# A change to a kernel

A Trainium2 kernel in raw Bass. Each change is traced through the code before it is run; then its result is given, and at the end why.

## The inputs

From the reference program:

~~~python
D_MODEL = 1024
BATCH = 1
SEQ = 256
DEPTH = 2
N_EVEN = (DEPTH + 1) // 2
N_ODD = DEPTH // 2
A_WIDTH = D_MODEL // 2
A_GROUP = 128
A_GROUPS = A_WIDTH // A_GROUP
A_CHUNK = 128
LN_EPS = 1e-5
B_WIDTH = D_MODEL // 2
B_HEAD = 64
B_HEADS = B_WIDTH // B_HEAD
LORA_W = 64
LORA_A = 64
LORA_G = 128
GN_EPS = 64e-5
SHIFT_W = 3 * B_WIDTH + LORA_W + LORA_A + LORA_G
EVEN_IN = 2 * A_WIDTH + SHIFT_W
C_HEAD = 64
C_HEADS = D_MODEL // C_HEAD
C_PATTERNS = ((128, 1), (512, 4), (2048, 16))
Q_BLOCK = 128
NEG_INF = -1e30
D_FF = 2816
CONV_WIDTH = 3
RMS_EPS = 1e-6
N_EVEN_2 = (DEPTH + 1) // 2
N_ODD_2 = DEPTH // 2
N_SUB = 3
FFN_RES = 0.5
D_FF_2 = ((8 * D_MODEL // 3 + 127) // 128) * 128
POOL_WINDOWS = (2, 4, 8, 16)
POOL_GROUPS = len(POOL_WINDOWS)
POOL_DIM = D_MODEL // 2
POOL_GROUP_DIM = POOL_DIM // POOL_GROUPS
D_SSM = D_MODEL
SSD_HEADDIM = 64
SSD_HEADS = D_SSM // SSD_HEADDIM
SSD_GROUPS = 2
D_STATE = 128
CONV_K = 4
CONV_DIM = D_SSM + 2 * SSD_GROUPS * D_STATE
def setup_inputs(seed=0):
    out = dict(first_inputs(seed))
    for name, value in second_inputs(seed + 1).items():
        if name != "x":
            out[name + "_2"] = value
    for name, value in third_inputs(seed + 2).items():
        if name != "x":
            out[name + "_3"] = value
    return out
def setup_inputs(seed=0):
    import zlib
    import numpy as np
    out = dict(_drawn_inputs(seed))
    spreads = {}
    factors = {'ev_ln_g': 5.213,
     'ev_ln_b': 4.75,
     'ev_b_s': 3.521,
     'ev_w2': 6.523,
     'ev_a0': 2.914,
     'ev_k_k': 8.0,
     'ev_k_a': 6.025,
     'ev_gn_g': 6.441,
     'ev_gn_b': 5.47,
     'od_norm': 8.0,
     'pool_scale_2': 5.388,
     'ssd_conv_b_2': 6.823,
     'ssd_d_2': 6.97,
     'ssd_norm_g_2': 3.486,
     'mla_q_norm_g_2': 8.0,
     'mla_kv_norm_g_2': 7.605,
     'gla_out_norm_3': 3.205,
     'conv_b_3': 4.033}
    for name, (base, spread) in spreads.items():
        noise = np.random.default_rng([zlib.crc32(name.encode()), seed]).standard_normal(out[name].shape)
        drawn = base * np.exp(spread * noise) if base else spread * noise
        out[name] = jnp.asarray(drawn.astype(out[name].dtype))
    for name, factor in factors.items():
        out[name] = (out[name] * factor).astype(out[name].dtype)
    return out
~~~

## The kernel

This version passes the check below. Parts that the changes do not touch are left out, as marked.

~~~python
from contextlib import ExitStack
import numpy as np
import concourse.bass as bass
from concourse import mybir
F32 = mybir.dt.float32
F32R = mybir.dt.float32r
I32 = mybir.dt.int32
ALU = mybir.AluOpType
ACT = mybir.ActivationFunctionType
P = 128
T = 256
NCH = T // P
D = 1024
KD = D // P
DFF = 2816
KF = DFF // P
TILES = 16
UNIT = TILES * P
SLOTS = 3
HALF_E = float(np.exp(-0.5))
STREAM = [
# ... lines 22 to 29 left out
UNITS = 0
# ... lines 31 to 99 left out
class Steps:
# ... lines 101 to 107 left out
    def at(self, name):
        return self.known[name] if self.known is not None else 1
def three_blocks(nc, dram, out, counts):
    S = Steps(counts)
    stack = ExitStack()
    with stack:
        def sb(name, shape, dt=F32):
            return stack.enter_context(nc.sbuf_tensor(name, shape, dt))
        def sem(name):
            return stack.enter_context(nc.semaphore(name))
        ring = sb("ring", [P, SLOTS, UNIT])
        w_hi = sb("w_hi", [P, SLOTS, UNIT], F32R)
        w_lo = sb("w_lo", [P, SLOTS, UNIT], F32R)
        x = sb("x", [P, KD, T])
        h_hi = sb("h_hi", [P, KD, T], F32R)
# ... lines 123 to 129 stand in the diff
        const = sb("const", [P, NCONST])
        mod = sb("mod", [P, 144])
        modg = sb("modg", [P, 48])
        modr = sb("modr", [P, 48])
        mixed_size = 21504
        with ExitStack() as over:
            g_hi = over.enter_context(nc.sbuf_tensor("g_hi", [P, KF, T], F32R))
            g_lo = over.enter_context(nc.sbuf_tensor("g_lo", [P, KF, T], F32R))
            zs = over.enter_context(nc.sbuf_tensor("zs", [P, 2, 2, T], F32))
            acc = over.enter_context(nc.sbuf_tensor("acc", [P, 2, 2, T], F32))
            sil = over.enter_context(nc.sbuf_tensor("sil", [P, 2, T], F32))
            gf = over.enter_context(nc.sbuf_tensor("gf", [P, 2, T], F32))
        with ExitStack() as over:
            over.enter_context(nc.sbuf_tensor("below", [P, mixed_size - 8 * T], F32))
            e_hi = over.enter_context(nc.sbuf_tensor("e_hi", [P, 4, T], F32R))
            e_lo = over.enter_context(nc.sbuf_tensor("e_lo", [P, 4, T], F32R))
        mix = sb("mix", [P, mixed_size])
        ps = [stack.enter_context(nc.psum_tensor(f"ps{i}", [P, 512], F32)) for i in range(8)]
        w_full = [sem(f"w_full{i}") for i in range(SLOTS)]
        hi_ready, unit_done = sem("hi_ready"), sem("unit_done")
        lo_ready = [sem(f"lo_ready{i}") for i in range(SLOTS)]
# ... lines 151 to 159 left out
        def after(name):
            return steps[name.split(":")[0]], S.at(name)
        def step(name):
            S.mark(name)
            return steps[name.split(":")[0]], 1
# ... lines 165 to 182 left out
        ones, ident, blk64, tri = C("ones"), C("ident"), C("blk64"), C("tri", 256)
        eps_at = {e: const[:, CCOL["eps"] + j:CCOL["eps"] + j + 1] for e, j in EPS_COL.items()}
        order = [n for n, _, _ in STREAM]
# ... lines 186 to 189 left out
        for name in order:
# ... lines 191 to 193 left out
        def hi(act, n, i=0):
            if not isinstance(i, int) or n < UNITS:
# ... lines 196 to 198 left out
                act.activation(w_hi[:, n % SLOTS], ring[:, n % SLOTS], ACT.Copy).then_inc(hi_ready, 1)
        def lo(dve, n, i=0):
            if not isinstance(i, int) or n < UNITS:
# ... lines 202 to 207 stand in the diff
            return pe.matmul(o, w[1], a_hi, start=False, stop=last, **kw)
        def a_unit(pe, n, bank, i=0, blocks=2, ks=KD, parts=None):
# ... lines 210 to 228 stand in the diff
                for k in range(ks):
                    c = (2 * k + b) * P
                    done = product(pe, ps[bank][:, b * T:(b + 1) * T], (w_hi[:, s, c:c + P], w_lo[:, s, c:c + P]),
                                   h_hi[:, k], h_lo[:, k], k == 0, k == ks - 1)
            done.then_inc(unit_done, 1)
        def a_unit_by_token(pe, n, bank):
            pe.wait_ge(lo_ready[n % SLOTS], n // SLOTS + 1)
            s = n % SLOTS
            for c in range(NCH):
                o = ps[bank][:, c * T:(c + 1) * T]
                for k in range(KD):
                    t = slice(c * P, (c + 1) * P)
                    wh, wl = w_hi[:, s, k * T:(k + 1) * T], w_lo[:, s, k * T:(k + 1) * T]
# ... lines 242 to 245 left out
        def b_unit(pe, n, i, a_hi, a_lo, first, last, tag=None):
            pe.wait_ge(lo_ready[n % SLOTS], n // SLOTS + 1 + i)
# ... lines 248 to 251 left out
            for kk, b in tiles:
                c = (8 * kk + b) * P
                done = product(pe, ps[2 + b // 2][:, (b % 2) * T:(b % 2 + 1) * T],
                               (w_hi[:, s, c:c + P], w_lo[:, s, c:c + P]), a_hi(kk), a_lo(kk),
                               first and kk == 0 and b % 2 == 0, last and kk == 1 and b % 2 == 1,
                               skip_group_check=True)
# ... lines 258 to 260 left out
        def norm_act(act, tag, src, kb, size, eps, ready, shift=None, dst=0, split=True, between=None):
            norm_act_squares(act, tag, src, kb, eps, ready, dst)
            if between:
                between()
            norm_act_root(act, tag, size, eps)
            if split:
                norm_act_parts(act, tag, kb, shift, dst)
        def norm_act_squares(act, tag, src, kb, eps, ready, dst=0):
            act.activation(root[:, 2:3], eps_at[eps], ACT.Sqrt)
            for q in range(kb // 2):
                for w in ready(q):
                    act.wait_ge(*w)
                act.activation(hf[:, dst + 2 * q:dst + 2 * q + 2], src[:, 2 * q:2 * q + 2],
# ... lines 274 to 280 stand in the diff
                act.wait_ge(*after(f"dve:{tag}.h{k}"))
                src, dest = hf[:, dst + k], h_hi[:, dst + k]
                done = act.activation(dest, src, ACT.Copy) if shift is None else \
                    act.activation(dest, src, ACT.Identity, bias=shift(k))
                done.then_inc(*step(f"act:{tag}.hi{k}"))
# ... lines 286 to 317 stand in the diff
                                         scalar=gain(k), in1=rstd_over, op0=ALU.mult,
                                         op1=ALU.mult).then_inc(*step(f"dve:{tag}.h{k}"))
            for q in range(kb // 2 if split else 0):
                dve.wait_ge(*after(f"act:{tag}.hi{2 * q + 1}"))
                k = dst + 2 * q
                if shift is None:
                    done = dve.tensor_tensor(h_lo[:, k:k + 2], hf[:, k:k + 2], h_hi[:, k:k + 2], ALU.subtract)
                else:
                    for j in range(2):
# ... lines 327 to 334 stand in the diff
                                             x[:, 2 * q:2 * q + 2], ALU.add)
                else:
                    for b in range(2):
                        done = dve.scalar_tensor_tensor(out=x[:, 2 * q + b], in0=ps[2 + q][:, b * T:(b + 1) * T],
# ... lines 339 to 344 stand in the diff
                    pe.wait_ge(*after(waits[l]))
                far = 2 * l >= KD
                end = l == count[name] - 1
# ... lines 348 to 353 stand in the diff
        def b_stage_dve(dve, name, owed=0):
            for l in range(count[name] - owed):
                lo(dve, BASE[name] + l + SLOTS)
        def groups(eng, name, first, number, body):
# ... lines 358 to 361 left out
            turns = (number - peel) // 3
            if turns > 1:
                with eng.Fori(0, turns, 1) as i:
                    for j in range(3):
                        body(b + first + peel + j, i)
                peel += 3 * turns
            for l in range(first + peel, first + number):
                body(b + l, 0)
        def a_stage_pe(pe, name, parts, ch, by_token=0, half_last=False, ks=KD, before={}):
# ... lines 371 to 412 left out
        MODS = {"ffn0": 0, "ffn1": 1, "ffn2": 2, "ffn3": 3}
        FFN_TURNS = 9
# ... lines 415 to 417 left out
        def mod_dve(dve, f, j, i):
            dve.wait_ge(m_full[j], 16 * (FFN_TURNS * f + 1) + i * 16)
            for b in range(2):
                done = dve.tensor_tensor_reduce(out=m_ring[:, j, b], in0=m_ring[:, j, b], in1=m_cs, scale=1.0, scalar=0.0,
                                                op0=ALU.mult, op1=ALU.add, accum_out=m_sum[:, 2 * j + b:2 * j + b + 1])
            done.then_inc(m_done, 1)
            if j == 1:
                dve.wait_ge(m_done, 2 * FFN_TURNS * f + 2 + i * 2)
                dve.tensor_tensor(mod[:, bass.ds(36 * f + i * 4, 4)], m_sum[:],
                                  vec[:, bass.ds(VCOL["mod_b_2"] + 36 * f + i * 4, 4)], ALU.add).then_inc(m_part, 1)
                dve.wait_ge(m_part, FFN_TURNS * f + 1 + i)
# ... lines 429 to 435 left out
            dve.wait_ge(*after(f"dve:mod{l}"))
        def ffn_order(eng, name, up, down):
            b = BASE[name]
            up(0, b, 0), up(1, b + 1, 0)
            up(2, b + 2, 0), up(3, b + 3, 0), down(0, b + 4, 0)
            turns = FFN_TURNS - (name == order[-1])
            with eng.Fori(0, turns, 1) as i:
                up(4, b + 5, i), up(5, b + 6, i), down(1, b + 7, i)
            for j in range(turns + 2, 11):
                up(2 * j, b + 3 * j - 1, 0), up(2 * j + 1, b + 3 * j, 0), down(j - 1, b + 3 * j + 1, 0)
            down(10, b + 32, 0)
        def ffn_pe(pe, name, parts):
            f = int(name[3:])
            conv = name in conv_ffns
            def up(m, n, i):
# ... lines 451 to 455 left out
                a_unit(pe, n, m % 2, i, parts=parts if m == 0 else None)
# ... lines 457 to 462 left out
        def ffn_act(act, name):
            f = int(name[3:])
            conv = name in conv_ffns
            def up(m, n, i):
                e = m % 2
                act.wait_ge(unit_done, n + 1 + i * 3)
                if conv:
# ... lines 470 to 473 left out
                    for half in range(2):
                        done = act.activation(acc[:, e, half], ps[e][:, half * T:(half + 1) * T], ACT.Identity,
                                              scale=vat("fcw" + name[3:], 88 + 22 * half + m + i * 2),
# ... lines 477 to 487 left out
                dst = g_hi[:, m] if isinstance(i, int) else g_hi[:, m + 2 * i]
                act.activation(dst, gf[:, e], ACT.Copy).then_inc(ghi_done, 1)
# ... lines 490 to 498 left out
        def ffn_dve(dve, name):
            f = int(name[3:])
            conv = name in conv_ffns
            def up(m, n, i):
                e = m % 2
                if conv:
# ... lines 505 to 507 left out
                    for half in range(2):
                        dve.scalar_tensor_tensor(out=acc[:, e, half, 1:T], in0=zs[:, e, half, 0:T - 1],
                                                 scalar=vat("fcw" + name[3:], 44 + 22 * half + m + i * 2),
                                                 in1=acc[:, e, half, 1:T], op0=ALU.mult,
                                                 op1=ALU.add).then_inc(taps_done, 1)
                    for half in range(2):
                        dve.wait_ge(taps_done, k + half + 1 + i * 8)
                        dve.scalar_tensor_tensor(out=acc[:, e, half, 2:T], in0=zs[:, e, half, 0:T - 2],
                                                 scalar=vat("fcw" + name[3:], 22 * half + m + i * 2),
                                                 in1=acc[:, e, half, 2:T], op0=ALU.mult,
                                                 op1=ALU.add).then_inc(taps_done, 1)
                if m % 2 == 0:
                    lo(dve, n + SLOTS, i)
                dve.wait_ge(silu_done, 22 * f + m + 1 + i * 2)
                if 22 * f + m >= 2:
                    dve.wait_ge(glo_done, 22 * f + m - 1 + i * 2)
                if conv:
# ... lines 525 to 531 stand in the diff
            def down(j, n, i):
                if j == 0 and name in ("ffn0", "ffn3"):
                    dve.wait_ge(*after(f"act:{name}.c"))
                if j == 10 and name in ("ffn1", "ffn3"):
                    mod_gains(dve, MODS[name] // 2)
            ffn_order(dve, name, up, down)
        def ffn_pool(pool, name):
            f = int(name[3:])
            def up(m, n, i):
                pool.wait_ge(ghi_done, 22 * f + m + 1 + i * 2)
# ... lines 542 to 547 stand in the diff
        EB, EW = 5632, 9216
        ev_raw = carve(0, 22, T)
        ORDER = (12, 13, 4, 5, 6, 7, 0, 1, 2, 3, 8, 9, 10, 11)
# ... lines 551 to 794 left out
        def head_over(pe, tag, first):
# ... lines 796 to 801 left out
            done.then_inc(*step(f"pe:{tag}over"))
# ... lines 803 to 819 left out
        def ev_act_early(act):
            raw, pm = ev_raw, ev_pm
            for l in range(EV_UNITS):
# ... lines 823 to 826 left out
                if 3 <= l < 10:
                    act.wait_ge(z_free, zbase["ev_in"] + l)
                    for b in ORDER[2 * l - 6:2 * l - 4]:
                        act.activation(pm[:, b], raw[:, raw_of[b]], ACT.Copy, scale=omu[:, b:b + 1]).then_inc(*step(f"act:ev.p{b}"))
# ... lines 831 to 841 left out
                if l == 6:
                    act.wait_ge(*after("dve:ev.kk0"))
                    act.wait_ge(unit_done, BASE["ev_in"] + 1)
                    act.activation(hf[:, 0:4], ev_kk, ACT.Square).then_inc(*step("act:ev.kksq"))
# ... lines 846 to 853 left out
                if l == 8:
                    act.wait_ge(*after("dve:ev.kkm"))
                    act.activation(hroot[:, 0], hroot[:, 0], ACT.Sqrt).then_inc(*step("act:ev.kkr"))
                    act.wait_ge(*after("pe:ev.cum"))
                    act.wait_ge(*after("dve:ev.p9"))
                    for b in range(4):
                        done = act.activation(ev_e1[:, b].rearrange("p c e t -> p (c e t)"), ps[3 + b][:], ACT.Exp,
                                              scale=-HALF_E)
# ... lines 862 to 865 left out
                if l == 10:
                    act.wait_ge(*after("pe:ev.f"))
                    act.activation(ev_f, ps[7][:, 0:4], ACT.Exp, scale=-HALF_E).then_inc(*step("act:ev.f"))
# ... lines 869 to 872 left out
        def ev_act(act):
# ... lines 874 to 902 left out
            act.activation(hf[:, 0:4], ev_oc, ACT.Square).then_inc(*step("act:ev.osq"))
# ... lines 904 to 910 left out
        def ev_dve_early(dve):
            raw, pm = ev_raw, ev_pm
            for l in range(EV_UNITS):
# ... lines 914 to 923 left out
                if l == 5:
# ... lines 925 to 929 left out
                    dve.reciprocal(rstd[:], rms[:]).then_inc(*step("dve:ev.lrstd"))
                    dve.wait_ge(*after("dve:ev.lrstd"))
                    dve.tensor_tensor(ev_xc, ev_xc, by_block(rstd[:], 4), ALU.mult).then_inc(*step("dve:ev.v1"))
# ... lines 933 to 937 left out
                if l == 7:
# ... lines 939 to 943 left out
                    dve.tensor_tensor(pm[:, 4:8], pm[:, 4:8], hf[:, 4:8], ALU.mult).then_inc(*step("dve:ev.k"))
                if l == 8:
# ... lines 946 to 954 left out
                    dve.reciprocal(hroot[:, 1], hroot[:, 0]).then_inc(*step("dve:ev.krs"))
# ... lines 956 to 968 left out
        def ev_dve(dve):
# ... lines 970 to 988 left out
            dve.tensor_tensor(h_lo[:, 0:4], ev_ya, h_hi[:, 0:4], ALU.subtract).then_inc(*step("dve:ev.yalo"))
            for m in range(16):
# ... lines 991 to 996 left out
                dve.tensor_tensor(ev_m4[m // 8][:, m % 8].rearrange("p (f e) t -> p f e t", f=2),
                                  bank(6 + m % 2, 2, 2, P), tri2.unsqueeze(1).broadcast_to([P, 2, 2, P]), ALU.mult).then_inc(*step(f"dve:ev.m4_{m}"))
# ... lines 999 to 1045 left out
            dve.reciprocal(hroot[:, 1], hroot[:, 0]).then_inc(*step("dve:ev.ors"))
# ... lines 1047 to 1059 left out
            for j in range(2):
                dve.wait_ge(*after(f"act:ev.ybhi{j}"))
                dve.tensor_tensor(h_lo[:, 4 + 2 * j:6 + 2 * j], ev_yb[:, 2 * j:2 * j + 2], h_hi[:, 4 + 2 * j:6 + 2 * j],
                                  ALU.subtract).then_inc(*step(f"dve:ev.yblo{j}"))
# ... lines 1064 to 1071 left out
        norm_of = {
# ... lines 1073 to 1088 left out
        last_unit = dict(ffn_last)
        for a, b in (("ev", "ev_out"), ("dil", "od_out"), ("ssd", "ab_out"), ("mla", "mla_o"), ("gla", "mix_out")):
            if b in BASE:
                last_unit[a] = BASE[b] + count[b] - 1
# ... lines 1093 to 1100 left out
        def ev_all_pe(pe):
            ev_pe_early(pe)
            ev_pe(pe)
            b_stage_pe(pe, "ev_out", ["dve:ev.yalo", None, "dve:ev.yblo0", "dve:ev.yblo1"], "ev")
        def ev_all_act(act):
            ev_act_early(act)
            ev_act(act)
            b_stage_act(act, "ev_out", owed=1)
# ... lines 1109 to 1115 stand in the diff
            return ps[i % 4][:, 0:P], ps[i % 4][:, P:3 * P]
        def att_pe(pe, a):
# ... lines 1118 to 1120 left out
            for k in range(n + 3):
                if k < n:
# ... lines 1123 to 1127 left out
                    for j in range(last + 1):
                        for c in range(NCH):
                            for e, h in enumerate(pair):
                                q, key = terms[e][j]
                                done = pe.matmul(scores_of(h)[c], q[:, c * P:(c + 1) * P], key[:, 0:(c + 1) * P],
                                                 start=j == 0 and c == 0, stop=j == last, skip_group_check=True)
                    done.then_inc(*step(f"pe:{t}.s{k}"))
                m = k - 3
                if m >= 0:
                    pe.wait_ge(*after(f"act:{t}.pt{m}"))
                    if m % 2 == 0 and m >= 4:
                        pe.wait_ge(*after(f"dve:{t}.lo{m // 2 - 2}"))
# ... lines 1140 to 1159 left out
        def att_act(act, a):
            t, n = a["tag"], a["heads"] // 2
            for k in range(1, n + 4):
# ... lines 1163 to 1180 left out
                if m >= 0 and m % 2 == 1:
                    j = m // 2
                    act.wait_ge(*after(f"pe:{t}.o{m}"))
                    act.activation(h_hi[:, 2 * j:2 * j + 2], bank(6 + j % 2, 2, T), ACT.Copy).then_inc(*step(f"act:{t}.hi{j}"))
        def att_dve(dve, a):
            t, n = a["tag"], a["heads"] // 2
            for k in range(n + 3):
                if k < n:
# ... lines 1189 to 1191 left out
                    for h in (2 * k, 2 * k + 1):
                        for c in range(NCH):
                            done = dve.tensor_tensor_reduce(out=att_rows(a, h, c), in0=scores_of(h)[c], in1=a["bias"](h, c),
                                                            scale=1.0, scalar=-3e38, op0=ALU.add, op1=ALU.max,
# ... lines 1196 to 1201 left out
                if 0 <= m < n:
                    pair = slice(2 * m, 2 * m + 2)
                    dve.wait_ge(*after(f"act:{t}.e{m}"))
                    dve.reciprocal(a["st"][:, 3, pair], a["st"][:, 2, pair]).then_inc(*step(f"dve:{t}.r{m}"))
# ... lines 1206 to 1212 left out
                if m >= 0 and m % 2 == 1:
                    j = m // 2
                    dve.wait_ge(*after(f"act:{t}.hi{j}"))
                    dve.tensor_tensor(h_lo[:, 2 * j:2 * j + 2], bank(6 + j % 2, 2, T), h_hi[:, 2 * j:2 * j + 2],
                                      ALU.subtract).then_inc(*step(f"dve:{t}.lo{j}"))
# ... lines 1218 to 1227 left out
        dil = {
            "tag": "dil.att", "heads": 16, "scale": 0.125,
# ... lines 1230 to 1234 left out
        def dil_pe(pe):
# ... lines 1236 to 1238 left out
            b_stage_pe(pe, "od_out", att_parts(dil), "dil")
        def dil_act(act):
# ... lines 1241 to 1243 left out
            b_stage_act(act, "od_out", owed=1)
        def dil_dve(dve):
# ... lines 1246 to 1252 stand in the diff
        ml_k = carve(5632, 8, T)
        ml_v = carve(7680, NCH, D)
# ... lines 1255 to 1260 left out
        mla = {
            "tag": "mla.att", "heads": 16, "scale": float(1 / np.sqrt(96)),
# ... lines 1263 to 1269 left out
        def mla_pe(pe):
            for l in range(5):
                if l >= 3:
                    pe.wait_ge(z_free, zbase["mla_in"] + l - 2)
# ... lines 1274 to 1282 stand in the diff
                src = ml_in[:, 8] if j == 4 else ml_q[:, 8 + j]
                done = pe.matmul(bank(2 + j // 2, 2, T)[:, j % 2], ml_rot, src, start=True, stop=True)
            done.then_inc(*step("pe:mla.rot"))
            for w in ("act:mla.kv.hi1", "dve:mla.kv.lo0"):
                pe.wait_ge(*after(w))
            n = BASE["ukv"]
            pe.wait_ge(lo_ready[n % SLOTS], n // SLOTS + 1)
            for c in range(NCH):
                for half in range(2):
                    o = ps[6 * c + half][:]
                    for kk in range(2):
                        t = slice(c * P, (c + 1) * P)
                        e = kk * D + half * 512
                        wh, wl = w_hi[:, n % SLOTS, e:e + 512], w_lo[:, n % SLOTS, e:e + 512]
# ... lines 1297 to 1304 left out
        def mla_act(act):
# ... lines 1306 to 1319 left out
            act.wait_ge(*after("dve:mla.q.rstd"))
# ... lines 1321 to 1325 left out
            act.activation(ml_cos, ml_ang, ACT.Sin, scale=0.5).then_inc(*step("act:mla.sin"))
            act.wait_ge(unit_done, BASE["ukv"] + 1)
            for c in range(NCH):
                for half in range(2):
                    done = act.activation(ml_v[:, c, 512 * half:512 * half + 512], ps[6 * c + half][:], ACT.Copy)
# ... lines 1331 to 1335 left out
            for j in range(2):
                hi(act, BASE["ukv"] + j + SLOTS)
            att_act(act, mla)
            b_stage_act(act, "mla_o", owed=1)
        def mla_dve(dve):
            for l in range(3):
                lo(dve, BASE["mla_in"] + l + SLOTS)
            norm_dve_root(dve, "mla.q")
# ... lines 1344 to 1350 stand in the diff
            dve.wait_ge(*after("dve:mla.pos"))
            dve.tensor_scalar(ml_ang, ml_turn, ml_invf, None, ALU.mult).then_inc(*step("dve:mla.a0"))
# ... lines 1353 to 1355 left out
            dve.tensor_scalar(ml_turn, ml_turn, MAGIC, None, ALU.subtract).then_inc(*step("dve:mla.t1"))
# ... lines 1357 to 1363 left out
            norm_dve_parts(dve, "mla.kv", ml_in[:, 6:8], 2, lambda k: V("mla_kv_norm_g_2", k), dst=6)
# ... lines 1365 to 1378 left out
            dve.tensor_tensor(ml_q[:, 8:12], ml_q[:, 8:12], ml_t[:, 0:4], ALU.add)
            dve.tensor_tensor(ml_in[:, 8], ml_in[:, 8], ml_t[:, 4], ALU.add).then_inc(*step("dve:mla.rope"))
# ... lines 1381 to 1387 stand in the diff
        sd_cb = carve(6400, 12, T)
        sd_const = carve(9472, 3072)
# ... lines 1390 to 1408 left out
        def ssd_pool(pool):
# ... lines 1410 to 1424 left out
            pool.tensor_tensor(sd_pd, sd_pd, sd_u, ALU.subtract).then_inc(*step("pool:ssd.d"))
# ... lines 1426 to 1508 left out
        def ssd_act(act):
# ... lines 1510 to 1559 left out
            for j in range(4):
                act.wait_ge(*after(f"dve:ssd.yz{j}"))
                act.activation(hf[:, 2 * j:2 * j + 2], sd_y[:, 2 * j:2 * j + 2], ACT.Square).then_inc(*step(f"act:ssd.gsq{j}"))
# ... lines 1563 to 1570 left out
        def ssd_dve(dve):
# ... lines 1572 to 1640 left out
            for g in range(4):
                done = dve.scalar_tensor_tensor(out=h_lo[:, g], in0=bank(6 + g // 2, 2, T)[:, g % 2],
                                                scalar=V("pool_scale_2", g), in1=h_hi[:, g], op0=ALU.mult,
                                                op1=ALU.subtract)
            done.then_inc(*step("dve:ssd.plo"))
            dve.wait_ge(*after("act:ssd.grms"))
            dve.reciprocal(hroot[:, 1, 0:4], hroot[:, 0, 0:4]).then_inc(*step("dve:ssd.rs"))
            dve.wait_ge(*after("pe:ssd.gover"))
            for b in range(8):
                done = dve.scalar_tensor_tensor(out=hf[:, b], in0=sd_y[:, b], scalar=V("ssd_norm_g_2", b),
# ... lines 1651 to 1653 left out
            for j in range(4):
                dve.wait_ge(*after(f"act:ssd.yhi{j}"))
# ... lines 1656 to 1662 stand in the diff
        gl_q, gl_k, gl_r, gl_ga, gl_gb = (gl_proj[:, a:b] for a, b in ((0, 4), (4, 8), (8, 16), (16, 24), (24, 32)))
        gl_qb, gl_kb, gl_lr = gl_proj[:, 32:36], gl_proj[:, 36:40], gl_proj[0:16, 40]
# ... lines 1665 to 1685 left out
        def gla_pool(pool):
            pool.wait_ge(*after("act:gla.biasrow"))
            pool.dma_start(skew, gl_biasrow[0:8].unsqueeze(1).broadcast_to([8, P, 384])).then_inc(load_sem("skew"), 16)
# ... lines 1689 to 1691 left out
        def gla_pe(pe):
# ... lines 1693 to 1700 left out
            def sums():
# ... lines 1702 to 1758 left out
        def gla_act(act):
# ... lines 1760 to 1763 left out
            act.dma_start(gl_rel[32:33], dram["const"][0:1, CCOL["ones"]:CCOL["ones"] + 8]).then_inc(s, 16)
# ... lines 1765 to 1767 left out
            def forget():
# ... lines 1769 to 1773 left out
                act.activation(gl_tmp, gl_tmp, ACT.Exp, scale=-1.0).then_inc(*step("act:gla.exp"))
# ... lines 1775 to 1777 left out
                act.activation(gl_biasrow[0:8], ps[7][0:8, 0:384], ACT.Copy, scale=8.0).then_inc(*step("act:gla.biasrow"))
            def decays():
# ... lines 1780 to 1783 left out
                act.activation(gl_f, ps[4][:, 0:4], ACT.Exp, scale=-1 / 16).then_inc(*step("act:gla.e"))
# ... lines 1785 to 1795 left out
            for h in range(4):
                act.wait_ge(*after(f"pe:gla.o{h}"))
                act.activation(hf[:, 2 * h:2 * h + 2], bank(2 + h, 2, T), ACT.Square).then_inc(*step(f"act:gla.gsq{h}"))
# ... lines 1799 to 1815 left out
        def gla_dve(dve):
# ... lines 1817 to 1837 left out
            for b in range(8):
                if b % 2 == 0:
                    dve.wait_ge(*after(f"act:gla.gsq{b // 2}"))
                if b == 4:
                    dve.wait_ge(*after("act:gla.grms"))
                    dve.reciprocal(hroot[:, 1, 0:8], hroot[:, 0, 0:8]).then_inc(*step("dve:gla.grs"))
# ... lines 1844 to 1854 left out
            for h in range(4):
                s = slice(2 * h, 2 * h + 2)
                dve.wait_ge(*after(f"act:gla.ghi{h}"))
                dve.tensor_tensor(h_lo[:, s], gl_r[:, s], h_hi[:, s], ALU.subtract).then_inc(*step(f"dve:gla.glo{h}"))
# ... lines 1859 to 1864 left out
            lo(dve, BASE["br_gla"] + 3 + SLOTS)
            dve.wait_ge(load_sem("bias"), 16)
            att_dve(dve, moba)
            b_stage_dve(dve, "br_moba", owed=1)
            for q in range(4):
                s = slice(2 * q, 2 * q + 2)
# ... lines 1871 to 1874 left out
            for q in range(4):
                s = slice(2 * q, 2 * q + 2)
                dve.wait_ge(*after(f"act:gla.mhi{q}"))
# ... lines 1878 to 1884 stand in the diff
            @block.sync
            def _(sp):
# ... lines 1887 to 1889 left out
                for n in range(SLOTS):
                    sp.dma_start(ring[:, n], dram["weights"][n]).then_inc(w_full[n], 16)
                def units(n, end):
                    turns = (end - n) // 3
                    with sp.Fori(0, turns, 1) as i:
                        for j in range(3):
                            sp.wait_ge(lo_ready[(n + j) % SLOTS], (n + j) // SLOTS + i)
                            sp.dma_start(ring[:, (n + j) % SLOTS], dram["weights"][n + j + i * 3]).then_inc(
                                w_full[(n + j) % SLOTS], 16)
                    for m in range(n + 3 * turns, end):
                        sp.wait_ge(lo_ready[m % SLOTS], m // SLOTS)
                        sp.dma_start(ring[:, m % SLOTS], dram["weights"][m]).then_inc(w_full[m % SLOTS], 16)
                def mod_unit(f, j, i=0):
                    sp.dma_start(m_ring[:, j].rearrange("p b k -> p (b k)"),
                                 dram["modw"][2 * FFN_TURNS * f + j + i * 2]).then_inc(m_full[j], 16)
                at = SLOTS
                for s, f in MODS.items():
# ... lines 1907 to 1913 left out
                    for j in range(2):
                        if f:
                            sp.wait_ge(m_done, 2 * FFN_TURNS * f)
                        mod_unit(f, j)
                    with sp.Fori(0, FFN_TURNS - 1, 1) as i:
                        for j in range(3):
                            n = b + 11 + j
                            sp.wait_ge(lo_ready[n % SLOTS], n // SLOTS + i)
                            sp.dma_start(ring[:, n % SLOTS], dram["weights"][n + i * 3]).then_inc(w_full[n % SLOTS], 16)
                            if j < 2:
                                sp.wait_ge(m_done, 2 * FFN_TURNS * f + j + 1 + i * 2)
# ... lines 1925 to 1946 left out
            def _(act):
                act.wait_ge(const_in, 16)
                owed = None
                for i, s in enumerate(STAGES):
# ... lines 1951 to 1954 left out
                    owed = None if s.startswith("fin") else last_unit[s] + SLOTS
# ... lines 1956 to 1962 left out
            def _(dve):
# ... lines 1964 to 1967 left out
                owed = None
                lo(dve, 0)
                for i, s in enumerate(STAGES):
                    norm_dve(dve, s, x, KD, norm_of[s][0], shift=norm_of[s][1], split=not s.startswith("fin"),
                             to=x if s.startswith("fin") and s != "fin3" else None)
                    for n in ([1, 2] if i == 0 else [owed] if owed else []):
                        lo(dve, n)
                    owed = None if s.startswith("fin") else last_unit[s] + SLOTS
                    if s.startswith("ffn"):
                        ffn_dve(dve, s)
# ... lines 1978 to 1984 stand in the diff
                for s in STAGES:
                    if s.startswith("ffn"):
                        ffn_pool(pool, s)
                    elif s in mixers["pool"]:
# ... lines 1989 to 1992 left out
def a_units(w):
# ... lines 1994 to 1996 left out
    return full.reshape(KD, P, n // 256, 256).transpose(2, 1, 0, 3).reshape(n // 256, P, UNIT)
def b_units(w):
    return w.reshape(-1, 2, P, D).transpose(0, 2, 1, 3).reshape(-1, P, UNIT)
# ... lines 2000 to 2010 left out
def lay_out(a):
# ... lines 2012 to 2041 left out
    def gla_in():
        w = a["w_in_3"][0]
        c = np.cumsum([0, 512, 512, 1024, 1024, 16, 512, 512, 512, 2048])
        qa, ka, va, ra, lr, qb, kb, vb, gates = (w[:, c[j]:c[j + 1]] for j in range(9))
# ... lines 2046 to 2113 left out
~~~

## The check

Each version is built for the chip and then run in the instruction-level simulator with its race detector on. The run must end, and the outputs must be finite and agree with the reference within bounds. A version can fail by a data race, a semaphore race, a deadlock, NaN or inf, wrong values, a read of memory that it has not written, or a refusal by the build. The simulator fills memory that was never written with NaN and refuses most reads of bytes that still belong to an earlier tile.

## Change 1, to the kernel above

~~~diff
--- before.py
+++ after.py
@@ -123,7 +123,6 @@
         h_lo = sb("h_lo", [P, KD, T], F32R)
         hf = sb("hf", [P, KD, T])
         root = sb("root", [P, 3])
-        rtok = sb("rtok", [P, 2])
         rms = sb("rms", [P, T])
         rstd = sb("rstd", [P, T])
         vec = sb("vec", [P, NVEC])
@@ -202,6 +201,14 @@
                 dve.wait_ge(hi_ready, n + 1 + i * 3)
                 dve.tensor_tensor(w_lo[:, n % SLOTS], ring[:, n % SLOTS], w_hi[:, n % SLOTS],
                                   ALU.subtract).then_inc(lo_ready[n % SLOTS], 1)
+        def lo_half(dve, n, half):
+            cols = slice(half * UNIT // 2, (half + 1) * UNIT // 2)
+            if half == 0:
+                dve.wait_ge(hi_ready, n + 1)
+            done = dve.tensor_tensor(w_lo[:, n % SLOTS, cols], ring[:, n % SLOTS, cols], w_hi[:, n % SLOTS, cols],
+                                     ALU.subtract)
+            if half == 1:
+                done.then_inc(lo_ready[n % SLOTS], 1)
         def product(pe, o, w, a_hi, a_lo, first, last, **kw):
             pe.matmul(o, w[0], a_hi, start=first, stop=False, **kw)
             pe.matmul(o, w[0], a_lo, start=False, stop=False, **kw)
@@ -210,19 +217,18 @@
             pe.wait_ge(lo_ready[n % SLOTS], n // SLOTS + 1 + i)
             s = n % SLOTS
             if parts:
-                for b in range(2):
-                    for k in range(ks):
+                for k in range(ks):
+                    pe.wait_ge(*after(f"act:{parts}.hi{k}"))
+                    for b in range(2):
                         c, o = (2 * k + b) * P, ps[bank][:, b * T:(b + 1) * T]
-                        if b == 0:
-                            pe.wait_ge(*after(f"act:{parts}.hi{k}"))
                         pe.matmul(o, w_hi[:, s, c:c + P], h_hi[:, k], start=b == 0 and k == 0, stop=False,
                                   skip_group_check=True)
                         pe.matmul(o, w_lo[:, s, c:c + P], h_hi[:, k], start=False, stop=False, skip_group_check=True)
-                for b in range(2):
-                    for k in range(ks):
+                for k in range(ks):
+                    if k % 2 == 0:
+                        pe.wait_ge(*after(f"dve:{parts}.lo{k // 2}"))
+                    for b in range(2):
                         c, o = (2 * k + b) * P, ps[bank][:, b * T:(b + 1) * T]
-                        if b == 0 and k % 2 == 0:
-                            pe.wait_ge(*after(f"dve:{parts}.lo{k // 2}"))
                         done = pe.matmul(o, w_hi[:, s, c:c + P], h_lo[:, k], start=False, stop=b == 1 and k == ks - 1,
                                          skip_group_check=True)
             for b in range(0 if parts else blocks):
@@ -274,7 +280,7 @@
                                ACT.Square).then_inc(*step(f"act:{tag}.sq{q}"))
         def norm_act_root(act, tag, size, eps):
             act.wait_ge(*after(f"pe:{tag}.ss"))
-            act.activation(root[:, 0:2], ps[norm_banks(tag)[0]][:, 0:2], ACT.Sqrt, scale=1.0 / size,
+            act.activation(rms[:], ps[norm_banks(tag)[0]][:, 0:T], ACT.Sqrt, scale=1.0 / size,
                            bias=eps_at[eps]).then_inc(*step(f"act:{tag}.rms"))
         def norm_act_parts(act, tag, kb, shift=None, dst=0):
             for k in range(kb):
@@ -286,32 +292,20 @@
         def norm_banks(tag):
             return (3, 5) if tag == "mla.kv" else (6, 7)
         def norm_pe(pe, tag, kb, dst=0):
-            norm_pe_sums(pe, tag, kb, dst)
-            norm_pe_over(pe, tag)
-        def norm_pe_sums(pe, tag, kb, dst=0):
-            sums = norm_banks(tag)[0]
+            sums = ps[norm_banks(tag)[0]][:, 0:T]
             for k in range(kb):
                 if k % 2 == 0:
                     pe.wait_ge(*after(f"act:{tag}.sq{k // 2}"))
-                for c in range(NCH):
-                    done = pe.matmul(ps[sums][:, c:c + 1], hf[:, dst + k, c * P:(c + 1) * P], ones[:, 0:1],
-                                     start=k == 0 and c == 0, stop=k == kb - 1 and c == 1, skip_group_check=True)
+                done = pe.matmul(sums, ones, hf[:, dst + k], start=k == 0, stop=k == kb - 1)
             done.then_inc(*step(f"pe:{tag}.ss"))
-        def norm_pe_over(pe, tag):
-            over = norm_banks(tag)[1]
-            pe.wait_ge(*after(f"dve:{tag}.rstd"))
-            for c in range(NCH):
-                done = pe.matmul(ps[over][:, c * P:(c + 1) * P], rtok[:, c:c + 1].broadcast_to([P, P]), ident,
-                                 start=True, stop=True)
-            done.then_inc(*step(f"pe:{tag}.over"))
         def norm_dve(dve, tag, src, kb, gain, shift=None, dst=0, split=True, to=None):
             norm_dve_root(dve, tag)
             norm_dve_parts(dve, tag, src, kb, gain, shift, dst, split, to)
         def norm_dve_root(dve, tag):
             dve.wait_ge(*after(f"act:{tag}.rms"))
-            dve.reciprocal(rtok[:], root[:, 0:2]).then_inc(*step(f"dve:{tag}.rstd"))
+            dve.reciprocal(ps[norm_banks(tag)[1]][:, 0:T], rms[:]).then_inc(*step(f"dve:{tag}.rstd"))
         def norm_dve_parts(dve, tag, src, kb, gain, shift=None, dst=0, split=True, to=None):
-            dve.wait_ge(*after(f"pe:{tag}.over"))
+            dve.wait_ge(*after(f"dve:{tag}.rstd"))
             rstd_over = ps[norm_banks(tag)[1]][:, 0:T]
             for k in range(kb):
                 dve.scalar_tensor_tensor(out=hf[:, dst + k] if to is None else to[:, k], in0=src[:, k],
@@ -327,8 +321,10 @@
                         done = dve.scalar_tensor_tensor(out=h_lo[:, k + j], in0=hf[:, k + j], scalar=shift(k + j),
                                                         in1=h_hi[:, k + j], op0=ALU.add, op1=ALU.subtract)
                 done.then_inc(*step(f"dve:{tag}.lo{q}"))
-        def residual_dve(dve, tag, last_unit, factor=None):
+        def residual_dve(dve, tag, last_unit, factor=None, between=None):
             for q in range(4):
+                if q == 1 and between is not None:
+                    lo_half(dve, between, 0)
                 dve.wait_ge(*(after(f"pe:{tag}.b{q}") if q < 3 else (unit_done, last_unit + 1)))
                 if factor is None:
                     done = dve.tensor_tensor(x[:, 2 * q:2 * q + 2], ps[2 + q][:].rearrange("p (a b) -> p a b", a=2),
@@ -339,6 +335,8 @@
                                                         scalar=factor(2 * q + b), in1=x[:, 2 * q + b],
                                                         op0=ALU.mult, op1=ALU.add)
                 done.then_inc(*step(f"dve:{tag}.res{q}"))
+            if between is not None:
+                lo_half(dve, between, 1)
         def b_stage_pe(pe, name, waits, tag, shift=0):
             for l in range(count[name]):
                 if waits[l]:
@@ -348,6 +346,9 @@
                 b_unit(pe, BASE[name] + l, 0, lambda kk: e_hi[:, 2 * l + kk - KD] if far else h_hi[:, (2 * l + kk + shift) % KD],
                        lambda kk: e_lo[:, 2 * l + kk - KD] if far else h_lo[:, (2 * l + kk + shift) % KD],
                        l == 0, end, tag if end else None)
+        def between_of(s):
+            n = last_unit[s] + (1 if s.startswith("ffn") else 2)
+            return n if n < UNITS else None
         def b_stage_act(act, name, owed=0):
             for l in range(count[name] - owed):
                 hi(act, BASE[name] + l + SLOTS)
@@ -525,7 +526,7 @@
                     dve.wait_ge(taps_done, k + 4 + i * 8)
                 val = acc[:, e, 1] if conv else ps[e][:, T:2 * T]
                 dve.tensor_tensor(gf[:, e], val, sil[:, e], ALU.mult).then_inc(g_done, 1)
-                if m % 2 == 1:
+                if m % 2 == 1 and m < KF - 1:
                     lo(dve, n + SLOTS, i)
                 if name in MODS and not isinstance(i, int):
                     mod_dve(dve, MODS[name], m - 4, i)
@@ -542,6 +543,8 @@
                 dst, src = (g_lo[:, m], g_hi[:, m]) if isinstance(i, int) else (g_lo[:, m + 2 * i], g_hi[:, m + 2 * i])
                 pool.tensor_tensor(dst, gf[:, m % 2], src, ALU.subtract).then_inc(glo_done, 1)
             def down(j, n, i):
+                if j == 9 and n + SLOTS < UNITS:
+                    pool.wait_ge(lo_ready[(n + 2) % SLOTS], (n + 2) // SLOTS + 1)
                 if j < 10:
                     lo(pool, n + SLOTS, i)
             ffn_order(pool, name, up, down)
@@ -1109,7 +1112,7 @@
         def ev_all_dve(dve):
             ev_dve_early(dve)
             ev_dve(dve)
-            b_stage_dve(dve, "ev_out", owed=1)
+            b_stage_dve(dve, "ev_out", owed=2)
         mixers["pe"]["ev"], mixers["act"]["ev"], mixers["dve"]["ev"], mixers["pool"]["ev"] = \
             ev_all_pe, ev_all_act, ev_all_dve, ev_pool
         def scores_of(i):
@@ -1246,7 +1249,7 @@
             a_stage_dve(dve, "qkv")
             dve.wait_ge(load_sem("dil"), 16)
             att_dve(dve, dil)
-            b_stage_dve(dve, "od_out", owed=1)
+            b_stage_dve(dve, "od_out", owed=2)
         mixers["pe"]["dil"], mixers["act"]["dil"], mixers["dve"]["dil"] = dil_pe, dil_act, dil_dve
         ml_in = carve(0, 10, T)
         ml_q = carve(2560, 12, T)
@@ -1274,9 +1277,9 @@
                 if l == 4:
                     norm_pe(pe, "mla.q", 6)
                 a_unit(pe, BASE["mla_in"] + l, l % 3, 0, blocks=2 if l < 4 else 1, parts="mla" if l == 0 else None)
-            norm_pe_sums(pe, "mla.kv", 2, dst=6)
+            norm_pe(pe, "mla.kv", 2, dst=6)
             a_stage_pe(pe, "uq", "mla.q", 6, ks=6)
-            norm_pe_over(pe, "mla.kv")
+            pe.wait_ge(*after("dve:mla.kv.rstd"))
             pe.wait_ge(z_free, zbase["uq"] + 6)
             pe.wait_ge(load_sem("mla"), 32)
             for j in range(5):
@@ -1344,7 +1347,6 @@
             lo(dve, BASE["mla_in"] + 3 + SLOTS)
             norm_dve_parts(dve, "mla.q", ml_in, 6, lambda k: V("mla_q_norm_g_2", k))
             lo(dve, BASE["mla_in"] + 4 + SLOTS)
-            dve.wait_ge(*after("pe:mla.q.over"))
             norm_dve_root(dve, "mla.kv")
             dve.wait_ge(load_sem("mla"), 32)
             dve.tensor_copy(ml_turn, ml_pos.bitcast(I32)).then_inc(*step("dve:mla.pos"))
@@ -1381,7 +1383,7 @@
             att_dve(dve, mla)
             for j in range(2):
                 lo(dve, BASE["ukv"] + j + SLOTS)
-            b_stage_dve(dve, "mla_o", owed=1)
+            b_stage_dve(dve, "mla_o", owed=2)
         mixers["pe"]["mla"], mixers["act"]["mla"], mixers["dve"]["mla"] = mla_pe, mla_act, mla_dve
         sd_raw, sd_u, sd_z = carve(0, 12, T), carve(3072, 4, T), carve(4096, 8, T)
         sd_dt = carve(6144, T)
@@ -1656,7 +1658,7 @@
                 hi_, lo_ = (h_hi[:, 4 + 2 * j:6 + 2 * j], h_lo[:, 4 + 2 * j:6 + 2 * j]) if j < 2 else \
                     (e_hi[:, 2 * j - 4:2 * j - 2], e_lo[:, 2 * j - 4:2 * j - 2])
                 dve.tensor_tensor(lo_, hf[:, 2 * j:2 * j + 2], hi_, ALU.subtract).then_inc(*step(f"dve:ssd.ylo{j}"))
-            b_stage_dve(dve, "ab_out", owed=1)
+            b_stage_dve(dve, "ab_out", owed=2)
         mixers["pe"]["ssd"], mixers["act"]["ssd"], mixers["dve"]["ssd"], mixers["pool"]["ssd"] = \
             ssd_pe, ssd_act, ssd_dve, ssd_pool
         gl_proj = carve(0, 41, T)
@@ -1878,7 +1880,7 @@
                 p = (2 * q + 4) % KD
                 dve.tensor_tensor(h_lo[:, p:p + 2], gl_mixed[:, s], h_hi[:, p:p + 2], ALU.subtract).then_inc(*step(f"dve:gla.mlo{q}"))
             lo(dve, BASE["br_moba"] + 1 + SLOTS)
-            b_stage_dve(dve, "mix_out", owed=1)
+            b_stage_dve(dve, "mix_out", owed=2)
         mixers["pe"]["gla"], mixers["act"]["gla"], mixers["dve"]["gla"], mixers["pool"]["gla"] = \
             gla_pe, gla_act, gla_dve, gla_pool
         with nc.Block() as block:
@@ -1978,7 +1980,7 @@
                     elif s in mixers["dve"]:
                         mixers["dve"][s](dve)
                     if not s.startswith("fin"):
-                        residual_dve(dve, s, last_unit[s], norm_of[s][2])
+                        residual_dve(dve, s, last_unit[s], norm_of[s][2], between_of(s))
             @block.gpsimd
             def _(pool):
                 pool.wait_ge(const_in, 16)
~~~

### Trace

1. The hunks in order.
   - `rtok` is removed from SBUF.
   - `lo_half` is added. It writes half of a `w_lo` slot from `ring` and `w_hi`, and half 1 increments `lo_ready[n % SLOTS]`.
   - `a_unit` with `parts` swaps its k and b loops.
   - `norm_act_root` now writes `rms` [P,256]. `norm_pe` sums with a full `ones` operand, and `norm_pe_over` goes. The reciprocal writes PSUM bank 7 (bank 5 for mla.kv).
   - `residual_dve` gains `between`, and `between_of` is added.
   - `ffn_dve` guards its odd-m `lo` with `m < KF - 1`.
   - `ffn_pool` gains a `lo_ready` wait under `j == 9`.
   - Five `b_stage_dve` calls go to `owed=2`.
   - The mla PE and DVE norm order changes, with one DVE wait removed.
   - The residual call passes `between_of(s)`.

2. `a_unit` with `parts`. Is an accumulation bit cleared late? `start=b == 0 and k == 0` is issued first in the bank. b=1, k=0 then finds its bits clear and overwrites. The Trainium skill's PSUM page says that a start clears the whole 2 KiB bank over the written quadrants and that a later non-start matmul overwrites clear columns. Stop comes at b=1, k=7, the final matmul. The waits on `hi{k}` and `lo{k // 2}` still precede the reads for both b. The swap is sound.

3. The norm. `ps[6][:, 0:T]` gets `ones`.T @ `hf[:, dst + k]`, so each partition holds the column sum of each of the 256 tokens. K is 128, N is 256, and the output takes 1 KiB of a bank. Start is at k=0 and stop at k=kb-1. ACT reads that bank after `pe:{tag}.ss` and writes `rms`. DVE waits for `act:{tag}.rms`, reads `rms`, and writes fp32 to bank 7. A 4-byte VectorE write to PSUM is legal. `dve.wait_ge(*after(f"dve:{tag}.rstd"))` then orders the same-engine read. Each `scalar_tensor_tensor` has `src` in SBUF and one PSUM tensor, which is within the one-PSUM-input rule.

4. Does removing the over matmul drop an ordering? DVE's overwrite of `hf` follows `rms`, which follows `ss`, so PE has finished reading `hf`. PE's first `a_unit` waits for `hi0`, which follows `h0`, `rstd` and `rms`. Bank 6 has therefore been read before PE can reuse it. This closes.

5. mla. Can ACT overwrite `rms` for kv while DVE still reads it for q? `act.wait_ge(*after("dve:mla.q.rstd"))` is printed in `mla_act`; the kv norm lines around it are left out. Rotation writes banks 2, 3 and 4, and PE now waits for `dve:mla.kv.rstd`, so bank 3 has been read by ACT. Bank 5 is written by DVE alone in this interval on the printed lines. The removed DVE wait protected `rtok`, which no longer exists.

6. Lo accounting for a b-stage. With L the last unit, `b_stage_dve(..., owed=1)` covered lo up to L+2, and `owed=2` covers up to L+1. `between_of` gives L+2, and `owed` in the DVE program gives L+3. Each is produced once. `b_stage_act(..., owed=1)` still makes hi up to L+2 before the residual, so `lo_half` has its `hi_ready`. The mixers' counts agree.

7. Lo accounting for an ffn. Straight numbering gives up(20) at b+29, up(21) at b+30, down(9) at b+31 and down(10) at b+32. The last unit is b+32, and `between_of` gives b+33. Is b+33 really skipped by `if m % 2 == 1 and m < KF - 1:`? That depends on the value of `m` when unit b+30 is handled.
   - `turns = FFN_TURNS - (name == order[-1])` is 9 for every ffn except the last stage, and 8 for the last.
   - The loop is `up(4, b + 5, i), up(5, b + 6, i), down(1, b + 7, i)`.
   - First trip, i=0: unit b+6, m=5, lo of b+9.
   - Middle trip, i=4: unit b+18, m still 5, lo of b+21.
   - Last trip, i=8: unit b+30, m still 5, lo of b+33.
   - After it, `range(turns + 2, 11)` is `range(11, 11)`, which is empty; only `down(10, b + 32, 0)` remains.

8. So m is the Python constant 5 in a non-last ffn, `5 < 21` holds, and the loop body still issues `lo(dve, n + SLOTS, i)` for b+33. The new test is false only when up(21) is emitted as straight code. That happens in the last stage with turns = 8, where `lo` was already suppressed by `n < UNITS`. The guard thus removes nothing where it matters.

9. Does `lo` itself suppress it? `if not isinstance(i, int) or n < UNITS` admits every symbolic i. The lo of b+33 therefore runs and increments `lo_ready[(b+33) % 3]` to (b+33)//3 + 1.

10. The pool's added wait has the same flaw. down(9) is reached as j=1, i=8, so `j == 9` is false in non-last ffns. In the last one n+SLOTS = b+34 is at least UNITS. The wait is emitted nowhere. That causes no hang and gives no protection.

11. After the loop, `residual_dve` gets between = b+33, which is below UNITS for a non-last ffn. At q=1, `lo_half(dve, b+33, 0)` reads `ring[:, (b+33) % 3, 0:1024]`. Its only wait is `hi_ready >= b+34`, long since met. Half 1 reads the other 1024 columns and increments the same `lo_ready` again.

12. Who else touches that ring slot? The sync engine loads unit b+36 there after `sp.wait_ge(lo_ready[(n + j) % SLOTS], (n + j) // SLOTS + i)`. For b+36 the threshold is (b+33)//3 + 1, exactly what the loop's lo supplied in step 9. The DMA may then start at once, or after earlier units' waits on the same queue. Nothing makes it wait for `lo_half`, and `lo_half` does not wait for `w_full`. The DMA write of `ring` and the DVE read of it are unordered. The slot can also hold b+36 while `w_hi` holds b+33, giving a wrong low part.

13. Further effect: the second increment leaves that slot's count one too high. For b+36, PE's lo wait is met before its lo exists, and SP may refill the slot for b+39 before ACT or DVE has read b+36. Each of these two is again an unordered access. No wait needs a missing increment, so no hang appears first.

14. Weighing. The norm rewrite, the loop swap and the b-stage counts close. The doubled lo of b+33 occurs in every ffn that is not the last stage, on every schedule. The first thing met is the `ring` DMA for b+36 against the DVE read in `lo_half`, a data race on SBUF. Surplus semaphore counts and wrong values come behind it. The forecast is a report from the race detector at the end of the first such ffn.

Verdict before the run: it fails with a data race (chance of passing: 4 in 100).

### Result

The version failed with a data race.

~~~text
RaceCondition: Single-core race (core 0)
READ(ring) without proper synchronization with prior op WRITE(ring) that updates w_full0 to 288, but this READ only waited on w_full0 >= 272. The prior op is SDMA packets on HWDGE queue of SP (qSPDynamicHW) engines 0,1,2,3,4,5,6,7,8,9,10,11,12,13,14,15 (#73 on engine 0).
Prior Instruction I-225 :  SP DMACopy out=[dt.float32@ring_set:[[6144, 128], [1, 2048]], R64[SP_bcreg0_lo:SP_bcreg0_hi]] in=[dt.float32@in_weights_set:R[SP_tmp_223][[2048, 128], [1, 2048]], R64[SP_bcreg0_lo:SP_bcreg0_hi]] queue=qSPDynamicHW mode=Copy oob_is_err=True cce_op=AluOpType.bypass single_packet=False ant_dge_precooked=True  update:S[w_full0]+=16
Current Instruction I-12414 : DVE TensorTensor wait:S[hi_ready]>=49 out=[dt.float32r@w_lo_set:[[6144, 128], [1, 1024]]] in=[dt.float32@ring_set:[[6144, 128], [1, 1024]], dt.float32r@w_hi_set:[[6144, 128], [1, 1024]]] op=AluOpType.subtract 
~~~

## Trying a fix

Steps 7 to 12 found it. `hi_ready` >= 49 makes `lo_half` unit 48, loaded at `w_full0` 17 × 16 = 272; 288 is unit 51, admitted by the loop's earlier `lo`. The last trip needs straight code, so both guards act and `mod_dve` keeps nine turns.

~~~diff
--- before.py
+++ after.py
@@ -440,5 +440,5 @@
             up(0, b, 0), up(1, b + 1, 0)
             up(2, b + 2, 0), up(3, b + 3, 0), down(0, b + 4, 0)
-            turns = FFN_TURNS - (name == order[-1])
+            turns = FFN_TURNS - 1
             with eng.Fori(0, turns, 1) as i:
                 up(4, b + 5, i), up(5, b + 6, i), down(1, b + 7, i)
@@ -529,6 +529,6 @@
                 if m % 2 == 1 and m < KF - 1:
                     lo(dve, n + SLOTS, i)
-                if name in MODS and not isinstance(i, int):
-                    mod_dve(dve, MODS[name], m - 4, i)
+                if name in MODS and (not isinstance(i, int) or m >= 2 * FFN_TURNS + 2):
+                    mod_dve(dve, MODS[name], m % 2, FFN_TURNS - 1 if isinstance(i, int) else i)
             def down(j, n, i):
                 if j == 0 and name in ("ffn0", "ffn3"):
~~~

With eight trips, units b+29 to b+31 become straight code as `up(20)`, `up(21)` and `down(9)`. The unit b+33 then has only the two halves, and one increment admits b+36. The pool's new wait becomes live, but b+32 does not need b+34, so no cycle appears. The ninth `mod_dve` turn keeps its thresholds with i = 8. Left-out ffn lines and a later fault in the untested stages are the remaining risks. Chance of passing: 83 in 100.

The patched version passed the check.

The pass confirms that straight code for the last turn removes the doubled `lo`, and that the ninth `mod_dve` turn still meets its waits; the patched version was not run on a chip. This is a cure: the split halves and both guards stay, and it gives up only the ninth loop trip, now unrolled. No run tested the `mod_dve` hunk or the pool's now live wait alone. By the printed code the hunk is needed with eight trips: the old condition skips an integer `i`, so the ninth turn's four columns of `mod` would stay unwritten. Nothing shown proves the pool's wait necessary.

## Why change 1 failed

The rule is the one in the message: a read of `ring` must be ordered with the DMA writes of the same slot. Before the change, each unit had one `lo`, whose increment followed its read of the slot, and SP waited for that increment before it refilled the slot.

A chip would be harmed too (not run): the refill can land under the read, and the surplus increment releases later waits early.

The trace in hindsight. The forecast before the first run was right. Steps 7 and 8 decided it, and both hold: the last loop trip keeps m = 5. The result settles step 12's unordered refill. Step 10's missing pool wait is real, and the patched version emits it; step 13's surplus count is gone there as well. Step 5 rested partly on left-out kv norm lines in `mla_act`, and step 6's agreement of counts on left-out mixer lines; the patched version keeps both arrangements and passes. Two details of the trace are inexact, without effect on the forecast: step 2's stop at k=7 holds for ks = 8, and with ks = 6 it falls at k=5; in step 1, the printed mla DVE norm calls keep their order and only lose a wait.

To carry over. When a guard tests a Python index inside a body that a hardware loop also traces, remember that the index is one constant for all trips, so the guard cannot single out one of them. Count each unit's semaphore increments over the loop and the code around it.
